# A change to a kernel

A Trainium2 kernel in Tile for eight cores. Each change is traced through the code before it is run; then its result is given, and at the end why.

## The inputs

From the reference program:

~~~python
D_MODEL = 1024
BATCH = 1
SEQ = 1024
DEPTH = 1
ATTN_WIDTH = D_MODEL // 2
ATTN_HEAD_DIM = 64
ATTN_QK_DIM = ATTN_HEAD_DIM // 2
ATTN_HEADS = ATTN_WIDTH // ATTN_HEAD_DIM
POOL_WIDTH = D_MODEL // 4
POOL_WINDOWS = (2, 4, 8, 16)
POOL_GROUPS = len(POOL_WINDOWS)
POOL_GROUP_DIM = POOL_WIDTH // POOL_GROUPS
CONV_WIDTH = D_MODEL // 4
CONV_GROUPS = 4
CONV_K = 3
MIX_WIDTH = ATTN_WIDTH + POOL_WIDTH + CONV_WIDTH
IN_WIDTH = 3 * ATTN_WIDTH + POOL_WIDTH + 3 * CONV_WIDTH
D_FF = ((8 * D_MODEL // 3 + 255) // 256) * 256
Q_BLOCK = 128
EPS = 1e-6
kernel_name = "hymba_style_diffattn_pool_shortconv_encoder"
_drawn_inputs = setup_float32
def setup_float32(seed: int = 0) -> dict:
    key = jax.random.key(0)
    ks = jax.random.split(key, 20)
    f32 = jnp.float32
    n = lambda k, shape, s: jax.random.normal(k, shape, f32) * s
    return {
        "x": n(ks[0], (BATCH, SEQ, D_MODEL), 1.0),
        "c": n(ks[1], (BATCH, D_MODEL), 1.0),
        "w_ada": n(ks[2], (DEPTH, D_MODEL, 6 * D_MODEL), D_MODEL ** -0.5),
        "b_ada": n(ks[3], (DEPTH, 6 * D_MODEL), 0.02),
        "g_mix": 1.0 + n(ks[4], (DEPTH, D_MODEL), 0.1),
        "w_in": n(ks[5], (DEPTH, D_MODEL, IN_WIDTH), D_MODEL ** -0.5),
        "lambda_q1": n(ks[6], (DEPTH, ATTN_QK_DIM), 0.1),
        "lambda_k1": n(ks[7], (DEPTH, ATTN_QK_DIM), 0.1),
        "lambda_q2": n(ks[8], (DEPTH, ATTN_QK_DIM), 0.1),
        "lambda_k2": n(ks[9], (DEPTH, ATTN_QK_DIM), 0.1),
        "g_subln": 1.0 + n(ks[10], (DEPTH, ATTN_WIDTH), 0.1),
        "w_pool": n(ks[11], (DEPTH, POOL_GROUPS, POOL_GROUP_DIM, POOL_GROUP_DIM), POOL_GROUP_DIM ** -0.5),
        "pool_scale": 1.0 + n(ks[12], (DEPTH, POOL_WIDTH), 0.1),
        "conv_w": n(ks[13], (DEPTH, CONV_K, CONV_WIDTH), 0.5),
        "w_out": n(ks[14], (DEPTH, MIX_WIDTH, D_MODEL), MIX_WIDTH ** -0.5),
        "g_ffn": 1.0 + n(ks[15], (DEPTH, D_MODEL), 0.1),
        "w_gate_up": n(ks[16], (DEPTH, D_MODEL, 2 * D_FF), D_MODEL ** -0.5),
        "w_down": n(ks[17], (DEPTH, D_FF, D_MODEL), D_FF ** -0.5),
        "g_final": 1.0 + n(ks[18], (D_MODEL,), 0.1),
    }
def setup_float32(seed=0):
    import zlib
    import numpy as np
    out = dict(_drawn_inputs(seed))
    spreads = {}
    factors = {'lambda_q1': 8.0, 'lambda_k1': 8.0, 'lambda_q2': 6.15, 'lambda_k2': 8.0}
    for name, (base, spread) in spreads.items():
        noise = np.random.default_rng([zlib.crc32(name.encode()), seed]).standard_normal(out[name].shape)
        drawn = base * np.exp(spread * noise) if base else spread * noise
        out[name] = __import__('jax').numpy.asarray(drawn.astype(out[name].dtype))
    for name, factor in factors.items():
        out[name] = (out[name] * factor).astype(out[name].dtype)
    return out
def setup_inputs():
    return {k: jnp.asarray(v).astype(jnp.bfloat16) for k, v in setup_float32(0).items()}
~~~

## The kernel

This version passes the check below.

~~~python
import contextlib
import numpy as np
import ml_dtypes
from concourse import bass, mybir
from concourse.libnrt import PhysicalAddress, logical_to_physical_core_id
from concourse.replica_groups import get_dma_mask_from_physical
BF = mybir.dt.bfloat16
F32 = mybir.dt.float32
AF = mybir.ActivationFunctionType
ALU = mybir.AluOpType
AX = mybir.AxisListType
ds = bass.ds
EPS = 1e-6
LAMBDA_INIT = 0.2
QSCALE = 32 ** -0.5
GROUPS = [list(range(8))]
A8 = ("core_a", "core_b", "hbm")
def input_shard_spec():
    return {
        "x": (None, A8, None),
        "c": (None, A8),
        "w_ada": (None, A8, None),
        "g_subln": (None, A8),
    }
def _tables():
    bf = ml_dtypes.bfloat16
    pos = np.arange(1024)
    blk, r = (pos // 128) * 128.0, (pos % 128) * 1.0
    one = np.ones(1024)
    aug = np.zeros((8, 5, 4, 1024))
    ct = np.zeros((8, 128, 128))
    edge = np.zeros((8, 128, 258))
    for h in range(8):
        s = 2.0 ** (-(h + 1))
        aug[h, :, 0] = [0 * one, -s * blk, -s * r, one, one]
        aug[h, :, 1] = [one, one, one, s * blk, s * r]
        aug[h, :, 2] = [one, -one, -one, -s * blk, -s * r]
        aug[h, :, 3] = aug[h, :, 0]
        k = np.arange(128)[:, None]
        q = np.arange(128)[None, :]
        ct[h] = -2.0 * s * np.maximum(0, k - q)
        edge[h, :, 0] = float(h > 0)
        edge[h, :, 1] = float(h < 7)
        t = h * 128 + np.arange(128)
        for g, w in enumerate((2, 4, 8, 16)):
            lo = np.clip(t - w // 2, 0, 1024)
            hi = np.clip(t + w - w // 2, 0, 1024)
            b = 64 * (g % 2)
            edge[h, b:b + 64, 2 + 128 * (g // 2):130 + 128 * (g // 2)] = 1.0 / (hi - lo)
    return dict(
        aug=aug.astype(bf), ct=ct.astype(bf),
        ident=np.eye(128).astype(bf), edge=edge.astype(np.float32),
    )
def kernel(tc, ins, outs):
    with contextlib.ExitStack() as es:
        _body(tc, ins, outs, es)
def _body(tc, ins, outs, es):
    nc = tc.nc
    T = {k: nc.inline_tensor(v, name="tab_" + k) for k, v in _tables().items()}
    x, w_in, w_ada = ins["x"][0], ins["w_in"][0], ins["w_ada"][0]
    w_out, w_gu, w_dn = ins["w_out"][0], ins["w_gate_up"][0], ins["w_down"][0]
    out = outs[0][0]
    PE, ACT, DVE, POOL, SP = nc.tensor, nc.scalar, nc.vector, nc.gpsimd, nc.sync
    SYNC = mybir.DependencyInfo(mybir.DependencyClass.Sync, mybir.DependencyReason.DATA)
    per = es.enter_context(tc.sbuf_pool(name="per", bufs=1))
    wk = es.enter_context(tc.sbuf_pool(name="wk", bufs=2))
    wts = es.enter_context(tc.sbuf_pool(name="wts", bufs=1))
    early = contextlib.ExitStack()
    ea = early.enter_context(tc.sbuf_pool(name="ea", bufs=1))
    mid = es.enter_context(tc.sbuf_pool(name="mid", bufs=1, side="right"))
    wpo = es.enter_context(tc.sbuf_pool(name="wpo", bufs=1, side="right"))
    attn = contextlib.ExitStack()
    at_ = attn.enter_context(tc.sbuf_pool(name="at_", bufs=1, side="right"))
    es.enter_context(tc.manual_schedule())
    ACT.preload_act_table_set("natural_log_exp_and_others")
    wz = per.tile([128, 512], BF, name="wz")
    DVE.memset(wz[:], 0.0)
    xo = per.tile([128, 1024], BF, name="xo")
    SP.dma_start(out=xo[:], in_=x)
    crow = per.tile([1, 128], BF, name="crow")
    SP.dma_start(out=crow[:], in_=ins["c"][:, :])
    ident = per.tile([128, 128], BF, name="ident")
    SP.dma_start(out=ident[:], in_=T["ident"][:, :])
    wa = ea.tile([128, 48, 128], BF, name="wa")
    adav = w_ada.rearrange("p (m c) -> p m c", c=128)
    SP.dma_start(out=wa[:, 0:16, :], in_=adav[:, 0:16, :])
    pid = SP.partition_id()
    pid_g = POOL.partition_id()
    G = ea.tile([128, 2, 10, 512], BF, name="G")
    Gv = G[:].rearrange("p a r (j c) -> p a r j c", c=128)
    for a in range(2):
        POOL.memset(Gv[:, a, 0, :, 120:128], 0.0)
        POOL.memset(Gv[:, a, 9, :, 0:8], 0.0)
    sm = per.tile([72, 128], BF, name="sm")
    for (o, n, src) in ((0, 48, ins["b_ada"][0]), (48, 8, ins["g_mix"][0]), (56, 8, ins["g_ffn"][0]),
                        (64, 6, ins["conv_w"][0].rearrange("k c -> (k c)")), (70, 2, ins["pool_scale"][0])):
        POOL.dma_start(out=sm[o:o + n, :], in_=src.rearrange("(a p) -> a p", p=128))
    wbd = mid.tile([128, 2, 128], BF, name="wbd")
    POOL.memset(wbd[:], 0.0)
    QK = at_.tile([128, 3, 1024], BF, name="QK")
    DVE.memset(QK[:].rearrange("p a b -> p (a b)").bitcast(F32), 0.0)
    nmt = [at_.tile([128, 128], BF, name=f"nm{b}") for b in range(2)]
    for b in range(2):
        DVE.memset(nmt[b][:], 0.0)
    KR = [slice(64 * p, 64 * p + 64) for p in range(2)]
    wr = ea.tile([128, 8, 192], BF, name="wr")
    for s in range(3):
        SP.dma_start(out=wr[:, :, s * 64:(s + 1) * 64],
                     in_=w_in[:, ds(pid * 64 + s * 512, 64)].rearrange("(j p) c -> p j c", p=128))
    for p in range(2):
        SP.dma_start(out=QK[64 * p + 32:64 * p + 37, :], in_=T["aug"][ds(pid, 1), :, 0:3, :].rearrange("o a b c -> (o a) b c"))
    CT = at_.tile([128, 128], BF, name="CT")
    SP.dma_start(out=CT[:], in_=T["ct"][ds(pid, 1)].rearrange("o a c -> (o a) c"))
    lv = per.tile([128, 4, 32], BF, name="lv")
    for i, nm in enumerate(("lambda_q1", "lambda_k1", "lambda_q2", "lambda_k2")):
        SP.dma_start(out=lv[:, i, :], in_=ins[nm][0].partition_broadcast(128))
    gb = per.tile([128, 64], BF, name="gb")
    SP.dma_start(out=gb[:], in_=ins["g_subln"][0].partition_broadcast(128))
    edge = mid.tile([128, 258], F32, name="edge")
    SP.dma_start(out=edge[:], in_=T["edge"][ds(pid, 1)].rearrange("o a b -> (o a) b"))
    for g in range(4):
        b = 64 * (g % 2)
        SP.dma_start(out=wbd[b:b + 64, g // 2, b:b + 64], in_=ins["w_pool"][0, g])
    bulk, issued = [], []
    wpc = wpo.tile([128, 8, 1024], BF, name="wpc", offset=0)
    wo = wpo.tile([128, 8, 1024], BF, name="wo", offset=16384)
    NT = [(i * 512, 512) for i in range(5)] + [(2560, 256)]
    NF = len(NT)
    gsrc = w_gu.rearrange("(j p) c -> p j c", p=128)
    wg, wd = {}, {}
    def q_wpc(o):
        bulk.append(lambda: SP.dma_start(out=wpc[:, :, o:o + 256], in_=w_in[:, 1536 + o:1792 + o].rearrange("(j p) c -> p j c", p=128)))
    q_wpc(0)
    for h in range(2):
        bulk.append(lambda h=h: SP.dma_start(out=wa[:, 16 + 16 * h:32 + 16 * h, :], in_=adav[:, 16 + 16 * h:32 + 16 * h, :]))
    for o in (256, 512, 768):
        q_wpc(o)
    for h in range(4):
        bulk.append(lambda h=h: SP.dma_start(out=wo[:, 2 * h:2 * h + 2, :], in_=w_out[256 * h:256 * h + 256, :].rearrange("(j p) c -> p j c", p=128)))
    def q_gu(pool, i):
        def go(b, h):
            o, n = NT[i]
            if i not in wg:
                wg[i] = pool().tile([128, 2, 8, n], BF, name=f"wg{i}")
            return SP.dma_start(out=wg[i][:, b, 4 * h:4 * h + 4], in_=gsrc[:, 4 * h:4 * h + 4, 2816 * b + o:2816 * b + o + n])
        for b in range(2):
            for h in range(2):
                bulk.append(lambda b=b, h=h: go(b, h))
    def q_dn(i):
        def go(h):
            o, n = NT[i]
            nj = n // 128
            if i not in wd:
                wd[i] = (pools["late1"].tile([128, nj, 1024], BF, name=f"wd{i}") if i < 4 else
                         wpo.tile([128, nj, 1024], BF, name=f"wd{i}", offset=20480 + 8192 * (i - 4)))
            s = slice(h * nj // 2, (h + 1) * nj // 2)
            return SP.dma_start(out=wd[i][:, s], in_=w_dn[o + s.start * 128:o + s.stop * 128, :].rearrange("(j p) c -> p j c", p=128))
        for h in range(2):
            bulk.append(lambda h=h: go(h))
    pools = {}
    for i in range(NF):
        q_gu((lambda: wts) if i < 4 else (lambda: pools["late2"]) if i == 4 else (lambda: pools["late1"]), i)
        if i > 0:
            q_dn(i - 1)
    q_dn(NF - 1)
    gfb = per.tile([128, 1024], BF, name="gfb")
    bulk.append(lambda: SP.dma_start(out=gfb[:], in_=ins["g_final"][:].partition_broadcast(128)))
    def pump(n, after=None):
        for _ in range(min(n, len(bulk))):
            d = bulk.pop(0)()
            if len(issued) >= 3:
                tc.add_manual_dep(d.ins, issued[-3].ins.name, SYNC, reason="pace")
            if after is not None:
                tc.add_manual_dep(d.ins, after.ins.name, SYNC, reason="gate")
                after = None
            issued.append(d)
    eps = per.tile([128, 1], F32, name="eps")
    DVE.memset(eps[:], EPS)
    one11 = per.tile([1, 1], BF, name="one11")
    DVE.memset(one11[:], 1.0)
    vaug = at_.tile([128, 8, 2, 65], BF, name="vaug")
    DVE.memset(vaug[:, :, :, 64:65], 1.0)
    def rsqrt(dst, ss, n, tag, bias=eps):
        ln = wk.tile([128, dst.shape[1]], F32, name="ln", tag="ln" + tag)
        ACT.activation(out=ln[:], in_=ss, func=AF.Ln, bias=bias[:], scale=1.0 / n)
        return ACT.activation(out=dst, in_=ln[:], func=AF.Exp, scale=-0.5)
    xoT = per.tile([128, 8, 128], BF, name="xoT")
    madA = ea.tile([128, 8, 16], F32, name="madA")
    madB = per.tile([128, 8, 32], F32, name="madB")
    mpA = per.tile([128, 16], F32, name="mpA")
    mpB = per.tile([128, 32], F32, name="mpB")
    smT = per.tile([128, 72], F32, name="smT")
    modsA = per.tile([128, 16], F32, name="modsA")
    modsB = per.tile([128, 32], F32, name="modsB")
    A1 = per.tile([128, 8], F32, name="A1")
    A2 = per.tile([128, 8], F32, name="A2")
    sh1b = per.tile([128, 8], BF, name="sh1b")
    ps = es.enter_context(tc.psum_pool(name="ps", bufs=1))
    BK = 2048
    pst = ps.tile([128, 512], F32, name="pst", offset=0)
    tp = [ps.tile([128, 4, 128], BF, name=f"tp{a}", offset=(1 + a) * BK) for a in range(2)]
    smp = ps.tile([128, 72], BF, name="smp", offset=3 * BK)
    pq = [ps.tile([128, 512], F32, name=f"pq{h}", offset=(4 + h) * BK) for h in range(2)]
    pvb = ps.tile([128, 64], F32, name="pvb", offset=3 * BK)
    pv = ps.tile([128, 8, 64], F32, name="pv", offset=6 * BK)
    def warm(pt, n):
        for _ in range(n):
            PE.matmul(pt[:], lhsT=wz[:, 0:128], rhs=wz[:], start=True, stop=True)
    dmy = ps.tile([128, 512], F32, name="dmy", offset=7 * BK)
    warm(dmy, 5)
    PE.matmul(pst[:, 0:1], lhsT=crow[:], rhs=one11[:], start=True, stop=True)
    warm(dmy, 2)
    ce = per.tile([128, 1], F32, name="ce")
    cact = per.tile([128, 1], BF, name="cact")
    ss = per.tile([128, 2], F32, name="ss")
    sst = per.tile([128, 1], F32, name="sst")
    rs = per.tile([128, 1], F32, name="rs")
    junk = wk.tile([128, 1024], BF, name="junk", bufs=1)
    xs = wk.tile([128, 1024], BF, name="xs", bufs=1)
    ACT.activation(out=junk[:, 0:512], in_=xo[:, 0:512], func=AF.Square, accum_out=ss[:, 0:1])
    DVE.scalar_tensor_tensor(out=junk[:, 512:1024], in0=xo[:, 512:1024], scalar=1.0, in1=xo[:, 512:1024],
                             op0=ALU.mult, op1=ALU.mult, accum_out=ss[:, 1:2])
    DVE.tensor_tensor(out=sst[:], in0=ss[:, 0:1], in1=ss[:, 1:2], op=ALU.add)
    rsqrt(rs[:], sst[:], 1024, "x")
    ACT.activation(out=ce[:], in_=pst[:, 0:1], func=AF.Exp, scale=-1.0)
    for h in range(2):
        DVE.tensor_scalar(out=xs[:, h * 512:(h + 1) * 512], in0=xo[:, h * 512:(h + 1) * 512], scalar1=rs[:], scalar2=None, op0=ALU.mult)
    DVE.tensor_scalar(out=ce[:], in0=ce[:], scalar1=1.0, scalar2=None, op0=ALU.add)
    DVE.reciprocal(out=ce[:], in_=ce[:])
    DVE.tensor_tensor(out=cact[:], in0=pst[:, 0:1], in1=ce[:], op=ALU.mult)
    for j in range(8):
        PE.transpose(out=tp[j // 4][:, j % 4, :], in_=xs[:, j * 128:(j + 1) * 128], identity=ident[:])
    for m in range(16):
        PE.matmul(pst[:, 16 + m:17 + m], lhsT=wa[:, m, :], rhs=cact[:], start=True, stop=True)
    warm(dmy, 2)
    PE.transpose(out=smp[:], in_=sm[:], identity=ident[0:72, 0:72])
    warm(dmy, 3)
    DVE.tensor_copy(out=xoT[:, 0:4, :], in_=tp[0][:])
    ACT.copy(out=xoT[:, 4:8, :], in_=tp[1][:])
    DVE.tensor_copy(out=mpA[:], in_=pst[:, 16:32])
    ACT.copy(out=smT[:], in_=smp[:])
    with tc.collective(replica_groups=GROUPS, shared_outs=[madA[:], G[:, 0, 1:9, :], G[:, 1, 1:9, 0:256], G[:, 1, 1:9, 256:512]], sems=4) as cc:
        s0, s1, s2, s3 = cc.sems
        pat = "R p f -> S p R f"
        i0 = cc.remote_dma_broadcast_einops(madA[:], mpA[:], remote_sem=s0, repeat=pat)
        i1 = cc.remote_dma_broadcast_einops(G[:, 0, 1:9, :], xoT[:, 0:4, :].rearrange("p a b -> p (a b)"), remote_sem=s1, repeat=pat)
        i2 = cc.remote_dma_broadcast_einops(G[:, 1, 1:9, 0:256], xoT[:, 4:6, :].rearrange("p a b -> p (a b)"), remote_sem=s2, repeat=pat)
        i3 = cc.remote_dma_broadcast_einops(G[:, 1, 1:9, 256:512], xoT[:, 6:8, :].rearrange("p a b -> p (a b)"), remote_sem=s3, repeat=pat)
        cc.wait_inc(s0, i0, acquire=[madA[:]])
        cc.wait_inc(s1, i1, acquire=[G[:, 0, 1:9, :]])
        cc.wait_inc(s2, i2, acquire=[G[:, 1, 1:9, 0:256]])
        cc.wait_inc(s3, i3, acquire=[G[:, 1, 1:9, 256:512]])
    DVE.tensor_reduce(out=modsA[:], in_=madA[:].rearrange("p r m -> p m r"), axis=AX.X, op=ALU.add)
    DVE.tensor_tensor(out=modsA[:], in0=modsA[:], in1=smT[:, 0:16], op=ALU.add)
    DVE.scalar_tensor_tensor(out=A1[:], in0=modsA[:, 8:16], scalar=1.0, in1=smT[:, 48:56], op0=ALU.add, op1=ALU.mult)
    gate = DVE.tensor_copy(out=sh1b[:], in_=modsA[:, 0:8])
    pump(10, after=gate)
    ws = ea.tile([128, 8, 192], BF, name="ws")
    for j in range(8):
        if j % 5 < 3:
            DVE.tensor_scalar(out=ws[:, j, :], in0=wr[:, j, :], scalar1=A1[:, j:j + 1], scalar2=None, op0=ALU.mult)
        else:
            ACT.activation(out=ws[:, j, :], in_=wr[:, j, :], func=AF.Copy, scale=A1[:, j:j + 1])
    for j in range(8):
        PE.matmul(pst[:, 64:65], lhsT=wr[:, j, 0:128], rhs=sh1b[:, j:j + 1], start=(j == 0), stop=(j == 7))
    for j in range(8):
        PE.matmul(pvb[:], lhsT=sh1b[:, j:j + 1].to_broadcast([128, 128]), rhs=wr[:, j, 128:192], start=(j == 0), stop=(j == 7))
    warm(dmy, 2)
    qkb = per.tile([128, 1], F32, name="qkb")
    qkbs = per.tile([128, 1], F32, name="qkbs")
    vb = per.tile([128, 64], F32, name="vb")
    vbl = per.tile([128, 64], F32, name="vbl")
    DVE.tensor_copy(out=qkb[:], in_=pst[:, 64:65])
    DVE.tensor_scalar(out=qkbs[:], in0=qkb[:], scalar1=QSCALE, scalar2=None, op0=ALU.mult)
    DVE.tensor_copy(out=vb[:], in_=pvb[:])
    hown = mid.tile([128, 8, 144], BF, name="hown")
    for j in range(8):
        DVE.tensor_scalar(out=hown[:, j, 8:136], in0=xoT[:, j, :], scalar1=A1[:, j:j + 1], scalar2=modsA[:, j:j + 1],
                          op0=ALU.mult, op1=ALU.add)
    lp = per.tile([128, 2, 32], F32, name="lp")
    ls = per.tile([128, 2], F32, name="ls")
    neglam = per.tile([128, 1], F32, name="neglam")
    gbs = per.tile([128, 64], F32, name="gbs")
    lv2 = lv[:].rearrange("p (a b) f -> p a b f", b=2)
    DVE.tensor_tensor(out=lp[:], in0=lv2[:, :, 0, :], in1=lv2[:, :, 1, :], op=ALU.mult)
    DVE.tensor_reduce(out=ls[:], in_=lp[:], axis=AX.X, op=ALU.add)
    def qk(j0, j1, h):
        for j in range(j0, j1):
            last = PE.matmul(pq[h][:], lhsT=ws[:, j, 0:128], rhs=Gv[:, j // 4, 1 + 4 * h:5 + 4 * h, j % 4, :],
                             start=(j == 0), stop=(j == 7), skip_group_check=True)
        return last
    qk(0, 4, 1)
    qk(0, 4, 0)
    qk(4, 6, 1)
    qk(4, 6, 0)
    qk(6, 8, 1)
    qk(6, 8, 0)
    halo = mid.tile([128, 8, 2, 8], BF, name="halo")
    for a in range(2):
        js = slice(4 * a, 4 * a + 4)
        POOL.tensor_copy(out=halo[:, js, 0, :], in_=Gv[:, a, ds(pid_g, 1), :, 120:128].rearrange("p o j c -> p (o j) c"))
        POOL.tensor_copy(out=halo[:, js, 1, :], in_=Gv[:, a, ds(pid_g + 2, 1), :, 0:8].rearrange("p o j c -> p (o j) c"))
    hv = halo[:].rearrange("p j s c -> p j (s c)")
    POOL.tensor_tensor(out=hv, in0=hv, in1=A1[:].unsqueeze(2).to_broadcast([128, 8, 16]), op=ALU.mult)
    POOL.tensor_tensor(out=hv, in0=hv, in1=modsA[:, 0:8].unsqueeze(2).to_broadcast([128, 8, 16]), op=ALU.add)
    for e in range(2):
        POOL.tensor_scalar(out=hown[:, :, 136 * e:136 * e + 8], in0=halo[:, :, e, :], scalar1=edge[:, e:e + 1],
                           scalar2=None, op0=ALU.mult)
    def groups(p):
        return slice(64 * p, 64 * p + 32), slice(64 + 32 * p, 96 + 32 * p), slice(32 * p, 32 * p + 32)
    def evac_q(h, p, a, b):
        D, RK, RQ = groups(p)
        ACT.activation(out=QK[D, 0, h * 512 + a:h * 512 + b], in_=pq[h][RQ, a:b], func=AF.Identity, bias=qkbs[RQ, :], scale=QSCALE)
    def evac_k(h, p):
        D, RK, RQ = groups(p)
        sl = slice(h * 512, (h + 1) * 512)
        if h == 1:
            ACT.activation(out=QK[D, 1, sl], in_=pq[h][RK, :], func=AF.Identity, bias=qkb[RK, :])
        else:
            DVE.tensor_scalar(out=QK[D, 1, sl], in0=pq[h][RK, :], scalar1=qkb[RK, :], scalar2=None, op0=ALU.add)
        POOL.tensor_copy(out=QK[D, 2, sl], in_=QK[D, 1, sl])
    for p in range(2):
        evac_q(1, p, 384, 512)
    for h in (1, 0):
        for p in range(2):
            evac_k(h, p)
    ACT.activation(out=ls[:], in_=ls[:], func=AF.Exp)
    for p in range(2):
        evac_q(1, p, 0, 384)
    for p in range(2):
        evac_q(0, p, 0, 512)
    DVE.scalar_tensor_tensor(out=neglam[:], in0=ls[:, 1:2], scalar=-LAMBDA_INIT, in1=ls[:, 0:1],
                             op0=ALU.add, op1=ALU.subtract)
    POOL.tensor_scalar(out=vbl[:], in0=vb[:], scalar1=neglam[:], scalar2=None, op0=ALU.mult)
    POOL.tensor_tensor(out=vb[:], in0=vb[:], in1=vbl[:], op=ALU.add)
    POOL.tensor_scalar(out=gbs[:], in0=gb[:], scalar1=1.0 - LAMBDA_INIT, scalar2=None, op0=ALU.mult)
    def vproj(i0, i1):
        for i in range(i0, i1):
            for j in range(8):
                PE.matmul(pv[:, i, :], lhsT=Gv[:, j // 4, 1 + i, j % 4, :], rhs=ws[:, j, 128:192],
                          start=(j == 0), stop=(j == 7))
    xf = xs[:].bitcast(F32)
    asend = per.tile([128, 8, 64], BF, name="asend")
    arecv = per.tile([128, 8, 64], BF, name="arecv")
    mixT = per.tile([128, 8, 128], BF, name="mixT")
    gt1b = per.tile([128, 1024], BF, name="gt1b")
    gt2b = per.tile([128, 1024], BF, name="gt2b")
    AT = at_.tile([128, 8, 64], F32, name="AT")
    asq = per.tile([128, 8], F32, name="asq")
    ars = per.tile([128, 8], F32, name="ars")
    mb = per.tile([128, 32], BF, name="mb")
    up = mid.tile([128, 2, 144], F32, name="up")
    cv = mid.tile([128, 2, 3, 144], F32, name="cv")
    yc = mid.tile([128, 2, 128], F32, name="yc")
    Stiles = {}
    red = {}
    PT = {}
    def S(t, h):
        qt = 7 - t
        s = Stiles[t, h] = ps.tile([128, 2, 512], F32, name="S", offset=0, bufs=2)
        qs = slice(qt * 128, (qt + 1) * 128)
        a, b = h * 512, (h + 1) * 512
        d0, d1 = qt * 128, (qt + 1) * 128
        e, z = min(b, d0), max(a, d1)
        diag = a <= d0 < b
        for k0, k1, slot, dg in ((a, e, 1, False), (z, b, 2, False), (d0, d1 if diag else d0, 1, True)):
            if k0 < k1:
                for p in range(2):
                    PE.matmul(s[:, p, k0 - a:k1 - a], lhsT=QK[KR[p], 0, qs], rhs=QK[KR[p], slot, k0:k1], start=True, stop=not dg)
        if diag:
            for p in range(2):
                PE.matmul(s[:, p, d0 - a:d1 - a], lhsT=CT[:], rhs=ident[:], start=False, stop=True)
    def mx(t, h, maps=slice(0, 2)):
        if t not in red:
            red[t] = wk.tile([128, 2, 2], F32, name="red")
        DVE.tensor_reduce(out=red[t][:, maps, h], in_=Stiles[t, h][:, maps], axis=AX.X, op=ALU.max)
    nms = {}
    def nmax(t, p0=0, p1=2):
        nms[t] = nmt[t % 2]
        DVE.tensor_reduce(out=nms[t][:, 32 + 64 * p0:64 * p1 - 31:64], in_=red[t][:, p0:p1, :], axis=AX.X, op=ALU.max, negate=True)
    OB = {}
    def ob():
        if not OB:
            OB[0] = ps.tile([128, 512], F32, name="OB", offset=7 * BK)
        return OB[0]
    Qm = {}
    def mr(t):
        qt = 7 - t
        PE.matmul(ob()[:, 260:388], lhsT=ident[:], rhs=QK[:, 0, qt * 128:(qt + 1) * 128], start=True, stop=False)
        PE.matmul(ob()[:, 260:388], lhsT=nms[t][:], rhs=ident[:], start=False, stop=True)
    def mrc(t, R=slice(0, 128)):
        if t not in Qm:
            Qm[t] = at_.tile([128, 128], BF, name="Qm", bufs=2)
        ACT.copy(out=Qm[t][R, :], in_=ob()[R, 260:388])
    ST = {}
    def st(t, g, maps=(0, 1)):
        qt = 7 - t
        for p in maps:
            ST[t, g, p] = ps.tile([128, 4, 128], F32, name="ST", offset=4 * BK, bufs=3)
        for ki in range(4):
            kt = 4 * g + ki
            ks = slice(kt * 128, (kt + 1) * 128)
            for p in maps:
                PE.matmul(ST[t, g, p][:, ki, :], lhsT=QK[KR[p], 2 if kt > qt else 1, ks], rhs=Qm[t][KR[p], :],
                          start=True, stop=(kt != qt))
            if kt == qt:
                for p in maps:
                    PE.matmul(ST[t, g, p][:, ki, :], lhsT=ident[:], rhs=CT[:], start=False, stop=True)
    def ex(t, g, maps=(0, 1)):
        if t not in PT:
            PT[t] = at_.tile([128, 2, 8, 128], BF, name="PT", bufs=2)
        for p in maps:
            ACT.activation(out=PT[t][:, p, 4 * g:4 * g + 4, :], in_=ST.pop((t, g, p))[:], func=AF.Exp)
    def pvm(t, p):
        o = 130 * (t % 2)
        for kt in range(8):
            PE.matmul(ob()[:, o + 65 * p:o + 65 * p + 65], lhsT=PT[t][:, p, kt, :], rhs=vaug[:, kt, p, :],
                      start=(kt == 0), stop=(kt == 7))
        if p == 1:
            PT.pop(t)
    OS = {}
    def oc(t):
        o = 130 * (t % 2)
        OS[t] = wk.tile([128, 2, 65], F32, name="OS", bufs=3)
        ACT.copy(out=OS[t][:].rearrange("q p c -> q (p c)"), in_=ob()[:, o:o + 130])
    def comb(t):
        O = ob()[:, 130 * (t % 2):130 * (t % 2) + 130].rearrange("q (p c) -> q p c", p=2)
        rc = wk.tile([128, 2], F32, name="rc")
        DVE.reciprocal(out=rc[:], in_=O[:, :, 64])
        yield
        tt = wk.tile([128, 64], F32, name="tt")
        DVE.scalar_tensor_tensor(out=tt[:], in0=O[:, 0, 0:64], scalar=rc[:, 0:1], in1=vb[:], op0=ALU.mult, op1=ALU.add)
        yield
        DVE.scalar_tensor_tensor(out=AT[:, 7 - t, :], in0=O[:, 1, 0:64], scalar=rc[:, 1:2], in1=tt[:], op0=ALU.mult, op1=ALU.add)
        yield
        jk = wk.tile([128, 64], F32, name="jk")
        DVE.scalar_tensor_tensor(out=jk[:], in0=AT[:, 7 - t, :], scalar=1.0, in1=AT[:, 7 - t, :], op0=ALU.mult, op1=ALU.mult,
                                 accum_out=asq[:, 7 - t:8 - t])
        yield
    SQ = at_.tile([128, 6, 64], F32, name="SQ")
    def comb_pool(t):
        O = OS.pop(t)
        rc = wk.tile([128, 2], F32, name="rc")
        DVE.reciprocal(out=rc[:], in_=O[:, :, 64])
        POOL.tensor_scalar(out=AT[:, 7 - t, :], in0=O[:, 0, 0:64], scalar1=rc[:, 0:1], scalar2=None, op0=ALU.mult)
        v = wk.tile([128, 64], F32, name="cmb")
        POOL.tensor_scalar(out=v[:], in0=O[:, 1, 0:64], scalar1=rc[:, 1:2], scalar2=None, op0=ALU.mult)
        POOL.tensor_tensor(out=v[:], in0=v[:], in1=vb[:], op=ALU.add)
        POOL.tensor_tensor(out=AT[:, 7 - t, :], in0=AT[:, 7 - t, :], in1=v[:], op=ALU.add)
        POOL.tensor_tensor(out=SQ[:, 4 - t, :], in0=AT[:, 7 - t, :], in1=AT[:, 7 - t, :], op=ALU.mult)
    def squares(a, b):
        DVE.tensor_reduce(out=asq[:, a:b], in_=SQ[:, a - 3:b - 3, :], axis=AX.X, op=ALU.add)
    def subln(a, b):
        n = b - a
        sc = xf[:, 0:64 * n].rearrange("p (n f) -> p n f", f=64)
        DVE.tensor_tensor(out=sc, in0=AT[:, a:b, :], in1=ars[:, a:b].unsqueeze(2).to_broadcast([128, n, 64]), op=ALU.mult)
        return DVE.tensor_tensor(out=asend[:, a:b, :], in0=sc, in1=gbs[:].unsqueeze(1).to_broadcast([128, n, 64]), op=ALU.mult)
    pada = {}
    def ada(m0, m1):
        if not pada:
            pada[0] = ob()[:, 388:420]
        for m in range(m0, m1):
            PE.matmul(pada[0][:, m:m + 1], lhsT=wa[:, 16 + m, :], rhs=cact[:], start=True, stop=True)
    def ada_send():
        ACT.copy(out=mpB[:], in_=pada[0])
        with tc.collective(replica_groups=GROUPS, shared_outs=[madB[:]], sems=1) as cc:
            inc = cc.remote_dma_broadcast_einops(madB[:], mpB[:], remote_sem=cc.sems[0], repeat="R p f -> S p R f")
            cc.wait_inc(cc.sems[0], inc, acquire=[madB[:]])
    mt = xf[:, 0:128].rearrange("p (a b) -> p a b", b=32)
    def mods():
        POOL.tensor_tensor(out=mt, in0=madB[:, 0:4], in1=madB[:, 4:8], op=ALU.add)
        POOL.tensor_tensor(out=mt[:, 0:2], in0=mt[:, 0:2], in1=mt[:, 2:4], op=ALU.add)
        POOL.tensor_tensor(out=modsB[:], in0=mt[:, 0], in1=mt[:, 1], op=ALU.add)
        POOL.tensor_tensor(out=modsB[:], in0=modsB[:], in1=smT[:, 16:48], op=ALU.add)
        POOL.tensor_copy(out=mb[:], in_=modsB[:])
        POOL.tensor_tensor(out=A2[:], in0=modsB[:, 16:24], in1=smT[:, 56:64], op=ALU.mult)
        POOL.tensor_tensor(out=A2[:], in0=A2[:], in1=smT[:, 56:64], op=ALU.add)
    def rows(pt, m0, n):
        for m in range(n):
            PE.transpose(out=pt[:, m * 128:(m + 1) * 128], in_=mb[:, m0 + m:m0 + m + 1].to_broadcast([128, 128]), identity=ident[:])
    s2t = mid.tile([128, 2, 143], F32, name="s2t")
    s4t = mid.tile([128, 2, 141], F32, name="s4t")
    s8t = mid.tile([128, 137], F32, name="s8t")
    s16t = mid.tile([128, 129], F32, name="s16t")
    dT = mid.tile([128, 2, 128], BF, name="dT")
    def f_pool():
        POOL.tensor_tensor(out=s2t[:], in0=up[:, :, 0:143], in1=up[:, :, 1:144], op=ALU.add)
        POOL.tensor_tensor(out=s4t[:], in0=s2t[:, :, 0:141], in1=s2t[:, :, 2:143], op=ALU.add)
        POOL.tensor_tensor(out=s8t[:], in0=s4t[:, 1, 0:137], in1=s4t[:, 1, 4:141], op=ALU.add)
        POOL.tensor_tensor(out=s16t[:], in0=s8t[:, 0:129], in1=s8t[:, 8:137], op=ALU.add)
        tot = [s2t[0:64, 0, 7:135], s4t[64:128, 0, 6:134], s8t[0:64, 4:132], s16t[64:128, 0:128]]
        for g in range(4):
            P = slice(64 * (g % 2), 64 * (g % 2) + 64)
            m_ = wk.tile([128, 128], F32, name="m_")
            c0 = 2 + 128 * (g // 2)
            POOL.tensor_tensor(out=m_[P, :], in0=tot[g], in1=edge[P, c0:c0 + 128], op=ALU.mult)
            POOL.tensor_tensor(out=dT[P, g // 2, :], in0=m_[P, :], in1=up[P, g // 2, 8:136], op=ALU.subtract)
    def conv():
        u = wk.tile([128, 2, 144], F32, name="u", bufs=1)
        DVE.tensor_tensor(out=u[:], in0=cv[:, :, 1, :], in1=cv[:, :, 0, :], op=ALU.mult)
        for t in range(2):
            ACT.activation(out=yc[:, t, :], in_=u[:, t, 7:135], func=AF.Copy, scale=smT[:, 64 + t:65 + t])
        for k in (1, 2):
            for t in range(2):
                DVE.scalar_tensor_tensor(out=yc[:, t, :], in0=u[:, t, 7 + k:135 + k], scalar=smT[:, 64 + 2 * k + t:65 + 2 * k + t],
                                         in1=yc[:, t, :], op0=ALU.mult, op1=ALU.add)
        DVE.tensor_tensor(out=mixT[:, 6:8, :], in0=yc[:], in1=cv[:, :, 2, 8:136], op=ALU.mult)
    def f_wbd():
        pt = ps.tile([128, 256], F32, name="wbp", offset=4 * BK)
        for t in range(2):
            PE.matmul(pt[:, t * 128:(t + 1) * 128], lhsT=wbd[:, t, :], rhs=dT[:, t, :], start=True, stop=True)
        yield
        for t in range(2):
            ACT.activation(out=mixT[:, 4 + t, :], in_=pt[:, t * 128:(t + 1) * 128], func=AF.Copy, scale=smT[:, 70 + t:71 + t])
    pcv = {}
    def pcm(t, n):
        if t not in pcv:
            pcv[t] = ps.tile([128, 3, 144], F32, name=f"pcv{t}", offset=(3 - t) * BK)
        m = (6, 4, 2)[n] + t
        for j in range(8):
            PE.matmul(pcv[t][:, n, :], lhsT=wpc[:, j, m * 128:(m + 1) * 128], rhs=hown[:, j, :], start=(j == 0), stop=(j == 7))
    def scale_out(j, eng=DVE):
        eng.tensor_tensor(out=wo[:, j, :], in0=wo[:, j, :], in1=gt1b[:], op=ALU.mult)
    pcu = ps.tile([128, 2, 144], F32, name="pcu", offset=5 * BK)
    def pcum(m):
        for j in range(8):
            PE.matmul(pcu[:, m, :], lhsT=wpc[:, j, m * 128:(m + 1) * 128], rhs=hown[:, j, :], start=(j == 0), stop=(j == 7))
    vproj(0, 4)
    S(0, 1)
    S(0, 0)
    vproj(4, 6)
    pcum(0)
    mx(0, 1, slice(0, 1))
    mx(0, 0, slice(0, 1))
    nmax(0, 0, 1)
    mr(0)
    mrc(0, slice(0, 64))
    mx(0, 1, slice(1, 2))
    mx(0, 0, slice(1, 2))
    nmax(0, 1, 2)
    pcum(1)
    st(0, 0, (0,))
    S(1, 1)
    ACT.copy(out=up[:], in_=pcu[:])
    f_pool()
    ex(0, 0, (0,))
    mr(0)
    mrc(0, slice(64, 128))
    vproj(6, 8)
    S(1, 0)
    st(0, 0, (1,))
    ada(0, 16)
    ACT.copy(out=vaug[:, :, 0, 0:64], in_=pv[:])
    ex(0, 0, (1,))
    ACT.activation(out=vaug[:, :, 1, 0:64], in_=pv[:], func=AF.Copy, scale=neglam[:])
    for t in range(8):
        if t > 0:
            mr(t)
            mrc(t)
            ex(t - 1, 1, (1,))
            if t < 7:
                S(t + 1, 0)
        if t < 7:
            mx(t + 1, 1)
            mx(t + 1, 0)
            nmax(t + 1)
        if t > 0:
            st(t, 0)
            ex(t, 0)
        if t < 6:
            S(t + 2, 1)
        if t == 7:
            squares(4, 8)
            rsqrt(ars[:, 4:8], asq[:, 4:8], 64, "a")
            pcm(0, 0)
        if t > 0:
            pvm(t - 1, 0)
            pvm(t - 1, 1)
        if t == 0:
            ada(16, 32)
            ada_send()
        if 0 < t < 6:
            oc(t - 1)
        st(t, 1)
        ex(t, 1, (0,))
        if t == 1:
            early.close()
            pools["late1"] = es.enter_context(tc.sbuf_pool(name="late1", bufs=1, reuse_waits="tile"))
            pump(11)
        if 1 < t < 7:
            comb_pool(t - 2)
        if t == 3:
            mods()
        if t == 6:
            grow = ps.tile([128, 1024], BF, name="grow", offset=0)
            rows(grow, 0, 8)
            for _ in comb(5):
                pass
        if t == 7:
            for h in range(2):
                DVE.tensor_copy(out=gt1b[:, 512 * h:512 * h + 512], in_=grow[:, 512 * h:512 * h + 512])
            for k in (2, 3, 6, 7):
                scale_out(k, POOL)
            pcm(0, 1)
    for k in (4, 5):
        scale_out(k)
    for _ in comb(6):
        pass
    squares(3, 4)
    subln(4, 8)
    ex(7, 1, (1,))
    rsqrt(ars[:, 1:4], asq[:, 1:4], 64, "a")
    pcm(0, 2)
    pvm(7, 0)
    pvm(7, 1)
    for _ in f_wbd():
        pass
    PARTS = ((0, 512), (512, 256), (768, 256))
    py = [ps.tile([128, w], F32, name=f"py{h}", offset=h * BK) for h, (c, w) in enumerate(PARTS)]
    def out_proj(lhs, rhs, h, start=False, stop=False):
        c, w = PARTS[h]
        PE.matmul(py[h][:], lhsT=lhs, rhs=rhs[:, c:c + w], start=start, stop=stop, skip_group_check=True)
    ACT.copy(out=cv[:, 0], in_=pcv[0][:])
    for _ in comb(7):
        pass
    rsqrt(ars[:, 0:1], asq[:, 0:1], 64, "a")
    subln(1, 4)
    sent = DVE.scalar_tensor_tensor(out=asend[:, 0, :], in0=AT[:, 0, :], scalar=ars[:, 0:1], in1=gbs[:], op0=ALU.mult, op1=ALU.mult)
    for n in range(3):
        pcm(1, n)
    for h in range(3):
        out_proj(ident[:], xo, h, start=True)
    attn.close()
    pools["late2"] = es.enter_context(tc.sbuf_pool(name="late2", bufs=1, side="right", reuse_waits="tile"))
    with tc.collective(replica_groups=GROUPS, shared_outs=[arecv[:]], sems=1) as cc:
        inc = cc.remote_dma_broadcast_einops(arecv[:], asend[:], remote_sem=cc.sems[0], rearrange="R p S f -> S p R f")
        cc.wait_inc(cc.sems[0], inc, acquire=[arecv[:]])
    h2T = xoT
    pa = ps.tile([128, 4, 128], BF, name="pa", offset=4 * BK)
    dm = ps.tile([128, 512], F32, name="dmy2", offset=4 * BK)
    prow = [ps.tile([128, 512], BF, name=f"prow{h}", offset=(5 + h) * BK) for h in range(2)]
    av = arecv[:].rearrange("p r f -> p (r f)")
    pump(100, after=sent)
    ACT.copy(out=cv[:, 1], in_=pcv[1][:])
    for k in (0, 1):
        scale_out(k)
    conv()
    s1v = per.tile([128, 3], F32, name="s1v")
    for h in range(2):
        rows(prow[h], 24 + 4 * h, 4)
        ACT.copy(out=gt2b[:, h * 512:(h + 1) * 512], in_=prow[h][:])
    for h in range(3):
        out_proj(mixT[:, 4, :], wo[:, 4, :], h)
    warm(ps.tile([128, 512], F32, name="dmy3", offset=7 * BK), 6)
    for j in range(4):
        PE.transpose(out=pa[:, j, :], in_=av[:, j * 128:(j + 1) * 128], identity=ident[:])
    for h in range(3):
        out_proj(mixT[:, 5, :], wo[:, 5, :], h)
    for j in (0, 2):
        ACT.copy(out=mixT[:, j:j + 2, :], in_=pa[:, j:j + 2, :])
    for h in range(3):
        for j in (0, 1, 2, 3, 7, 6):
            out_proj(mixT[:, j, :], wo[:, j, :], h, stop=(j == 6))
        jk2 = wk.tile([128, 1024], BF, name="junk", bufs=1)
        w = PARTS[h][1]
        ACT.activation(out=jk2[:, 0:w], in_=py[h][:], func=AF.Square, accum_out=s1v[:, h:h + 1])
    x1h = wpo.tile([128, 1024], BF, name="x1h", offset=0)
    pre = per.tile([128, 2], F32, name="pre")
    r1 = per.tile([128, 1], F32, name="r1")
    dr = per.tile([128, 128], BF, name="dr")
    def fold(sv):
        DVE.tensor_tensor(out=pre[:, 0:1], in0=sv[:, 0:1], in1=sv[:, 1:2], op=ALU.add)
        DVE.tensor_scalar(out=pre[:, 1:2], in0=pre[:, 0:1], scalar1=1.0 / 1024, scalar2=EPS, op0=ALU.mult, op1=ALU.add)
    DVE.tensor_copy(out=x1h[:, 0:512], in_=py[0][:])
    fold(s1v)
    DVE.tensor_copy(out=x1h[:, 512:768], in_=py[1][:])
    DVE.tensor_copy(out=x1h[:, 768:1024], in_=py[2][:])
    rsqrt(r1[:], s1v[:, 2:3], 1024, "1", bias=pre[:, 1:2])
    ACT.activation(out=dr[:], in_=ident[:], func=AF.Copy, scale=r1[:])
    warm(dm, 3)
    pa2 = [ps.tile([128, 4, 128], F32, name=f"pa2{b}", offset=(3 + 4 * b) * BK) for b in range(2)]
    for j in range(8):
        PE.matmul(pa2[j % 2][:, j // 2, :], lhsT=x1h[:, j * 128:(j + 1) * 128], rhs=dr[:], start=True, stop=True)
    warm(dm, 2)
    for j in range(8):
        b, k = j % 2, j // 2
        if b == 0:
            DVE.tensor_scalar(out=h2T[:, j, :], in0=pa2[b][:, k, :], scalar1=A2[:, j:j + 1], scalar2=modsB[:, 8 + j:9 + j],
                              op0=ALU.mult, op1=ALU.add)
        else:
            ACT.activation(out=h2T[:, j, :], in_=pa2[b][:, k, :], func=AF.Identity, scale=A2[:, j:j + 1],
                           bias=modsB[:, 8 + j:9 + j])
    ACT.preload_act_table_set("silu_and_others")
    pgu = [[ps.tile([128, 4, 128], F32, name=f"pgu{b}{i}", offset=(4 + 2 * i + b) * BK) for b in range(2)] for i in range(2)]
    pd = py
    aT = {}
    def gateup(i):
        o, n = NT[i]
        nj = n // 128
        t = pgu[i % 2]
        for b in range(2):
            for f in range(nj):
                for j in range(8):
                    for bb in (((0, 1) if b == 0 else ()) if i == 0 and f == 0 else (b,)):
                        PE.matmul(t[bb][:, f, :], lhsT=wg[i][:, bb, j, f * 128:(f + 1) * 128], rhs=h2T[:, j, :],
                                  start=(j == 0), stop=(j == 7))
        sg = wk.tile([128, 4, 128], F32, name="sg")
        ACT.activation(out=sg[:, 0:nj], in_=t[0][:, 0:nj], func=AF.Silu)
        aT[i] = wk.tile([128, 4, 128], BF, name="aT", bufs=3)
        for k in {2: (0,), 3: (1, 2), 4: (3,), 5: (4, 5)}.get(i, ()):
            scale_dn(k)
        DVE.tensor_tensor(out=aT[i][:, 0:nj], in0=t[1][:, 0:nj], in1=sg[:, 0:nj], op=ALU.mult)
    def scale_dn(i):
        nj = NT[i][1] // 128
        for a in range(0, nj, 2):
            DVE.tensor_tensor(out=wd[i][:, a:a + 2], in0=wd[i][:, a:a + 2],
                              in1=gt2b[:].unsqueeze(1).to_broadcast([128, 2, 1024]), op=ALU.mult)
    def down(i, h):
        c, w = PARTS[h]
        nj = NT[i][1] // 128
        for j in range(nj):
            PE.matmul(pd[h][:], lhsT=aT[i][:, j, :], rhs=wd[i][:, j, c:c + w],
                      start=False, stop=(i == NF - 1 and j == nj - 1), skip_group_check=True)
    for i in range(NF):
        gateup(i)
        if i >= 2:
            for h in range(3):
                down(i - 2, h)
    ACT.preload_act_table_set("natural_log_exp_and_others")
    ev = [wpo.tile([128, 7, 256], BF, name=f"ev{q}", offset=4096 * q) for q in range(4)]
    evs = wpo.tile([128, 4, 256], BF, name="evs", offset=16384)
    xg = [gt1b[:].bitcast(F32), mixT[:].rearrange("p a b -> p (a b)").bitcast(F32)]
    s2v = per.tile([128, 3], F32, name="s2v")
    for h, (c, w) in enumerate(PARTS):
        down(NF - 2, h)
        down(NF - 1, h)
        jk2 = wk.tile([128, 1024], BF, name="junk", bufs=1)
        ACT.activation(out=jk2[:, 0:w], in_=pd[h][:], func=AF.Square, accum_out=s2v[:, h:h + 1])
        if h < 2:
            DVE.tensor_tensor(out=xg[h][:, 0:w], in0=pd[h][:], in1=gfb[:, c:c + w], op=ALU.mult)
    r2 = per.tile([128, 1], F32, name="r2")
    fold(s2v)
    rsqrt(r2[:], s2v[:, 2:3], 1024, "1", bias=pre[:, 1:2])
    c, w = PARTS[2]
    DVE.tensor_tensor(out=xg[1][:, 256:512], in0=pd[2][:], in1=gfb[:, c:c + w], op=ALU.mult)
    for q in range(4):
        part = xg[q // 2][:, (q % 2) * 256:(q % 2) * 256 + 256]
        if q % 2 == 0:
            DVE.tensor_scalar(out=evs[:, q, :], in0=part, scalar1=r2[:], scalar2=None, op0=ALU.mult)
        else:
            ACT.activation(out=evs[:, q, :], in_=part, func=AF.Copy, scale=r2[:])
    with tc.collective(replica_groups=GROUPS, shared_outs=[e[:] for e in ev], sems=4) as cc:
        for arm in tc.SwitchCoreId([mybir.EngineType.Pool], n=128):
            r = arm.logical % 8
            phys = [logical_to_physical_core_id(arm.logical - r + k, arm.node_id_4) for k in range(8)]
            masks = [get_dma_mask_from_physical(p, phys[0]) for p in phys]
            root = PhysicalAddress.from_phys(phys[0], node_id=arm.node_id_4)
            if r == 0:
                cc.wait_entry_barrier(synchronizes=[e[:] for e in ev])
                for q in range(4):
                    cc.wait_inc(cc.sems[q], sum(bin(m).count("1") for m in masks[1:]), acquire=[ev[q][:]])
            else:
                for q in range(4):
                    cc.remote_dma(ev[q][:, r - 1, :], evs[:, q, :], remote_sem=cc.sems[q], pid=root.pnc,
                                  routing_id=root.rid, dma_engine_mask=masks[r])
    for q in (0, 2):
        SP.dma_start(out=out[0:128, q * 256:q * 256 + 512].rearrange("p (q f) -> p q f", q=2), in_=evs[:, q:q + 2, :], cond=(pid == 0))
    for q in range(4):
        SP.dma_start(out=out[128:1024, q * 256:(q + 1) * 256].rearrange("(r p) f -> p r f", p=128), in_=ev[q][:], cond=(pid == 0))
~~~

## The check

Each version is built for the chip and then run in the instruction-level simulator with its race detector on. The run must end, and the outputs must be finite and agree with the reference within bounds. A version can fail by a data race, a semaphore race, a deadlock, NaN or inf, wrong values, a read of memory that it has not written, or a refusal by the build. The simulator fills memory that was never written with NaN and refuses most reads of bytes that still belong to an earlier tile. Tile gives a tile its slot at its first write; tiles of one tag take their slots in the order in which the code first writes them, while other ready work may be reordered; a deadlock over slots is found when the kernel is built.

## Change 1, to the kernel above

~~~diff
--- before.py
+++ after.py
@@ -353,6 +353,7 @@
     cv = mid.tile([128, 2, 3, 144], F32, name="cv")
     yc = mid.tile([128, 2, 128], F32, name="yc")
     Stiles = {}
+    HALF = [slice(64 * h, 64 * h + 64) for h in (0, 1, 1, 0)]
     red = {}
     PT = {}
     def S(t, h):
@@ -368,8 +369,9 @@
                 for p in range(2):
                     PE.matmul(s[:, p, k0 - a:k1 - a], lhsT=QK[KR[p], 0, qs], rhs=QK[KR[p], slot, k0:k1], start=True, stop=not dg)
         if diag:
-            for p in range(2):
-                PE.matmul(s[:, p, d0 - a:d1 - a], lhsT=CT[:], rhs=ident[:], start=False, stop=True)
+            for i in range(4):
+                p, H = i % 2, HALF[i]
+                PE.matmul(s[:, p, d0 - a:d1 - a], lhsT=CT[H, :], rhs=ident[H, :], start=False, stop=(i > 1))
     def mx(t, h, maps=slice(0, 2)):
         if t not in red:
             red[t] = wk.tile([128, 2, 2], F32, name="red")
@@ -404,8 +406,10 @@
                 PE.matmul(ST[t, g, p][:, ki, :], lhsT=QK[KR[p], 2 if kt > qt else 1, ks], rhs=Qm[t][KR[p], :],
                           start=True, stop=(kt != qt))
             if kt == qt:
-                for p in maps:
-                    PE.matmul(ST[t, g, p][:, ki, :], lhsT=ident[:], rhs=CT[:], start=False, stop=True)
+                for i in range(4):
+                    p, H = i % 2, HALF[i]
+                    if p in maps:
+                        PE.matmul(ST[t, g, p][:, ki, :], lhsT=ident[H, :], rhs=CT[H, :], start=False, stop=(i > 1))
     def ex(t, g, maps=(0, 1)):
         if t not in PT:
             PT[t] = at_.tile([128, 2, 8, 128], BF, name="PT", bufs=2)
~~~

### Trace

1. The hunks.
 - Hunk 1: adds `HALF`, four partition slices in the order 0:64, 64:128, 64:128, 0:64.
 - Hunk 2, in `S`: the two K=128 matmuls `CT[:]` × `ident[:]` become four K=64 matmuls into `s[:, p, ...]`, with p = 0,1,0,1 and stop on i=2,3. It touches the S tile, offset 0, bufs=2, two banks per slot.
 - Hunk 3, in `st`: the same split with `ident[H, :]` × `CT[H, :]` into `ST[t, g, p]`, filtered by `maps`. It touches tag ST at 4*BK, bufs=3, one bank each.

2. Values first. Is the whole sum still formed? For p=0, i=0 takes rows 0–63 and i=2 rows 64–127; for p=1, i=1 takes 64–127 and i=3 takes 0–63. Each map gets both halves once. CT.T @ ident split over the contraction adds to CT.T, and ident.T @ CT adds to CT. The halves of each element are its value and zero, so the value is intact. Closed by `p, H = i % 2, HALF[i]`.

3. Flags. The diagonal piece of `S` starts with `start=True, stop=not dg`, so stop is False; i=0,1 keep the group open and i=2,3 close it, one per map. No other `start=True` falls in either bank between these lines, so the has_written bits survive. In `st`, the next ki's `start=True` comes after the closes in issue order.

4. Operands. `CT` and `ident` are [128,128] BF; both operands of a call begin at the same partition, 0 or 64, and K is 64. M=128 and N=128 fit one bank. `CT` is loaded by `SP.dma_start(out=CT[:], ...)`, `ident` likewise. `HALF` is defined before any call of `S`. No space is added.

5. Does `maps` drop a half? Single-map calls are `st(0, 0, (0,))` and `st(0, 0, (1,))`: t=0, qt=7, g=0, kt 0..3, so the branch never runs. Every diagonal call has both maps.

6. Row tiles. Before the change, which banks does each row tile write? `QK[KR[p], ...]` uses rows 0–63 for p=0 and 64–127 for p=1. In `S`, p picks a separate 2 KiB bank, since [2,512] F32 is 2048 bytes per p; in `st`, each p has its own tile. So rows 0–63 only wrote map 0's bank and rows 64–127 only map 1's. The old K=128 diagonal matmul used both row halves and so shared rows with every neighbour.

7. First trip, `S(0, 1)`: t=0, qt=7, h=1, a=512, d0=896, diag true. PE order, taking slot 0 (banks 0 and 1):
 - main p0: rows 0–63, bank 0; main p1: rows 64–127, bank 1
 - i=0: rows 0–63, bank 0
 - i=1: rows 64–127, bank 1
 - i=2: rows 64–127, bank 0
 - i=3: rows 0–63, bank 1
 i=0 and i=2 write the same 128 columns of bank 0, all four quadrants, from different row tiles; i=1 and i=3 do so in bank 1.

8. Does anything order i=0 before i=2? i=2 follows i=1 on the same rows, but i=1 shares neither rows nor bank with i=0. The Trainium skill's TensorE page says matmuls start and end in program order, which makes i=0 end before i=1, so the 0,1,1,0 order plausibly spaces the writes by one 128-column stream. Yet its PSUM page says different row tiles may not access one bank at the same time and that software must synchronize them, and it records a collision error at four or more columns. Here there are 128 columns. Program order on the queue is the only relation; Tile gives two TensorE instructions queue order only, which does not suffice across row tiles. No semaphore and no manual dependency stands between the lines.

9. Middle trip, `st(4, 0)`: qt=3, ki=3, banks A and B of ST: i=0 A rows 0–63, i=2 A rows 64–127, the same conflict. At t=5, qt=2, ki=2 is followed by ki=3, p0: rows 0–63 into A, after i=2's rows 64–127 in A, again unsynchronized. Last trip, `st(7, 0)`: qt=0, ki=0, same pairs. Every diagonal block repeats it.

10. Readers: `mx`, `ex` depend on the tiles' writers, the new matmuls included; Tile tracks them. That part holds.

11. Weighing: arithmetic, flags, operands and space all hold. What is left is the pair i=0/i=2 in one bank from different row tiles, met first in `S(0, 1)`. The spacing by issue order could satisfy a checker that credits in-order completion, which is the main path to a pass. The forecast is a PSUM bank conflict between unordered writes.

Verdict before the run: it fails with a data race (chance of passing: 27 in 100).

### Result

The version failed with a data race.

~~~text
concourse.bass_interp.WorkerRaceCondition: Worker process crashed during simulation: 1 (exit code 1), 2 (exit code 1), 3 (exit code 1), 4 (exit code 1), 5 (exit code 1), 6 (exit code 1), 7 (exit code 1), 8 (exit code 1)
Worker 1 raised bass_rust.PsumBankConflict: PSUM bank conflict (core 0): PE WRITE(S_434) and the earlier PE WRITE(S_434) both use PSUM bank 0, partitions 0-31, and nothing orders them: the earlier instruction is PE instruction #218 and engine PE is only synchronized with PE instructions through #140. PSUM collision: two Tensor Engine matmuls from different row tiles (stationary operands at SBUF partitions 0 and 64, tiling mode 64x128) write the same PSUM bank quadrant (partitions 0-127 and 0-127) without ordering. The PE array runs different row tiles of one tiling mode concurrently; on trn2 t [cut]
Prior Instruction I-439 :  PE Matmult out=[dt.float32@S_434_set+384:[[1024, 128], [1, 128]]] in=[dt.bfloat16@ident_124_set:[[128, 64], [1, 128]], dt.bfloat16@CT_157_set:[[128, 64], [1, 128]]] start_tensor_calc=False stop_tensor_calc=False tile_size=(64, 128) tile_position=(0, 0) ldweights=False  layer=timed_kernel
Current Instruction I-441 :  PE Matmult out=[dt.float32@S_434_set+384:[[1024, 128], [1, 128]]] in=[dt.bfloat16@ident_124_set+8192:[[128, 64], [1, 128]], dt.bfloat16@CT_157_set+8192:[[128, 64], [1, 128]]] start_tensor_calc=False stop_tensor_calc=True tile_size=(64, 128) tile_position=(64, 0) ldweights=False  layer=timed_kernel
Prior Instruction Traceback:
File "kernel.py", line 56, in kernel
_body(tc, ins, outs, es)
File "kernel.py", line 533, in _body
S(0, 1)
File "kernel.py", line 374, in S
PE.matmul(s[:, p, d0 - a:d1 - a], lhsT=CT[H, :], rhs=ident[H, :], start=False, stop=(i > 1))
Current Instruction Traceback:
File
~~~

## Trying a fix

Steps 7 and 8 found it: I-439 is i=0 and I-441 is i=2 of `S(0, 1)`, row tiles 0 and 64 in bank 0, with PE synchronized only through #140. Each second half needs a completion wait; step 9's later `ki` write is mended by issuing the diagonal block last.

~~~diff
--- before.py
+++ after.py
@@ -370,7 +370,11 @@
                     PE.matmul(s[:, p, k0 - a:k1 - a], lhsT=QK[KR[p], 0, qs], rhs=QK[KR[p], slot, k0:k1], start=True, stop=not dg)
         if diag:
+            half = {}
             for i in range(4):
                 p, H = i % 2, HALF[i]
-                PE.matmul(s[:, p, d0 - a:d1 - a], lhsT=CT[H, :], rhs=ident[H, :], start=False, stop=(i > 1))
+                m = PE.matmul(s[:, p, d0 - a:d1 - a], lhsT=CT[H, :], rhs=ident[H, :], start=False, stop=(i > 1))
+                if p in half:
+                    tc.add_manual_dep(m.ins, half[p].ins.name, SYNC, reason="rowtile")
+                half[p] = m
     def mx(t, h, maps=slice(0, 2)):
         if t not in red:
@@ -400,5 +404,5 @@
         for p in maps:
             ST[t, g, p] = ps.tile([128, 4, 128], F32, name="ST", offset=4 * BK, bufs=3)
-        for ki in range(4):
+        for ki in sorted(range(4), key=lambda k: 4 * g + k == qt):
             kt = 4 * g + ki
             ks = slice(kt * 128, (kt + 1) * 128)
@@ -407,8 +411,12 @@
                           start=True, stop=(kt != qt))
             if kt == qt:
+                half = {}
                 for i in range(4):
                     p, H = i % 2, HALF[i]
                     if p in maps:
-                        PE.matmul(ST[t, g, p][:, ki, :], lhsT=ident[H, :], rhs=CT[H, :], start=False, stop=(i > 1))
+                        m = PE.matmul(ST[t, g, p][:, ki, :], lhsT=ident[H, :], rhs=CT[H, :], start=False, stop=(i > 1))
+                        if p in half:
+                            tc.add_manual_dep(m.ins, half[p].ins.name, SYNC, reason="rowtile")
+                        half[p] = m
     def ex(t, g, maps=(0, 1)):
         if t not in PT:
~~~

Each second half waits for the first half of its map, and so for the earlier main matmuls in that bank. With the diagonal block last in `st`, only readers follow its halves, and no later `start=True` clears the bits. No space is added. The main risk is that a Sync dependency between two PE instructions is dropped in favour of queue order, which would leave the same message. Chance of passing: 70 in 100.

The patched version failed with a data race.

~~~text
concourse.bass_interp.WorkerRaceCondition: Worker process crashed during simulation: 1 (exit code 1), 7 (exit code 1)
Worker 1 raised bass_rust.PsumBankConflict: PSUM bank conflict (core 0): PE WRITE(S_434) and the earlier PE WRITE(S_434) both use PSUM bank 0, partitions 0-31, and nothing orders them: the earlier instruction is PE instruction #218 and engine PE is only synchronized with PE instructions through #140. PSUM collision: two Tensor Engine matmuls from different row tiles (stationary operands at SBUF partitions 0 and 64, tiling mode 64x128) write the same PSUM bank quadrant (partitions 0-127 and 0-127) without ordering. The PE array runs different row tiles of one tiling mode concurrently; on trn2 t [cut]
[cut]
~~~

### A second try, on top of the first

The run shows that the first cause was right and the patch fell short. The message again names `S_434`, bank 0, the earlier PE instruction #218 and synchronization only through #140, so the Sync dependency from one PE matmul to another added no wait; the rest is cut. #140 is the last matmul of `qk(6, 8, 1)`, at two instructions a matmul, and #218 is i=0; PE learned of #140 through the engine that evacuated `pq[1]`. PE is thus credited with its own completions when another engine relays them. The repair supplies that relay: after i=1 a DVE `memset` of `one11`, whose only reader is long past, waits for i=1, and i=2 waits for it. i=0 and the main matmuls are earlier on PE, i=3 later, so one relay serves both maps. `st` has the same pairs and gets the same.

~~~diff
--- before.py
+++ after.py
@@ -355,4 +355,11 @@
     Stiles = {}
     HALF = [slice(64 * h, 64 * h + 64) for h in (0, 1, 1, 0)]
+    hop = {}
+    def relay(i, m):
+        if i == 1:
+            hop[0] = DVE.memset(one11[:], 1.0)
+            tc.add_manual_dep(hop[0].ins, m.ins.name, SYNC, reason="rowtile")
+        if i == 2:
+            tc.add_manual_dep(m.ins, hop[0].ins.name, SYNC, reason="rowtile")
     red = {}
     PT = {}
@@ -370,11 +377,7 @@
                     PE.matmul(s[:, p, k0 - a:k1 - a], lhsT=QK[KR[p], 0, qs], rhs=QK[KR[p], slot, k0:k1], start=True, stop=not dg)
         if diag:
-            half = {}
             for i in range(4):
                 p, H = i % 2, HALF[i]
-                m = PE.matmul(s[:, p, d0 - a:d1 - a], lhsT=CT[H, :], rhs=ident[H, :], start=False, stop=(i > 1))
-                if p in half:
-                    tc.add_manual_dep(m.ins, half[p].ins.name, SYNC, reason="rowtile")
-                half[p] = m
+                relay(i, PE.matmul(s[:, p, d0 - a:d1 - a], lhsT=CT[H, :], rhs=ident[H, :], start=False, stop=(i > 1)))
     def mx(t, h, maps=slice(0, 2)):
         if t not in red:
@@ -411,12 +414,8 @@
                           start=True, stop=(kt != qt))
             if kt == qt:
-                half = {}
                 for i in range(4):
                     p, H = i % 2, HALF[i]
                     if p in maps:
-                        m = PE.matmul(ST[t, g, p][:, ki, :], lhsT=ident[H, :], rhs=CT[H, :], start=False, stop=(i > 1))
-                        if p in half:
-                            tc.add_manual_dep(m.ins, half[p].ins.name, SYNC, reason="rowtile")
-                        half[p] = m
+                        relay(i, PE.matmul(ST[t, g, p][:, ki, :], lhsT=ident[H, :], rhs=CT[H, :], start=False, stop=(i > 1)))
     def ex(t, g, maps=(0, 1)):
         if t not in PT:
~~~

Both edges now cross engines, as the gate in `pump` does, so real waits should appear on DVE and on PE. Each relay waits only for earlier program lines, so it closes no cycle, and it reuses `one11`, so no space is added. The diagonal block stays last in `st`, with only readers after its halves. The risks are a manual wait left out when the matmul is split from its weight load, or a further row-tile pair hidden so far. Chance of passing: 80 in 100.

The patched version passed the check.

The pass bears out that a wait relayed by DVE orders the two halves, where the first try's claim "Each second half waits for the first half of its map" did not hold. It cures the fault, though not run on a chip. It makes i=2 wait until i=1 has completed and moves the diagonal block in `st`; neither the reordering nor the relay in `st` was tested alone.

## Why change 1 failed

The rule is the Trainium skill's PSUM page's: different row tiles of one tiling mode must not write one bank and 32-partition quadrant at the same time, and software has to order them. Before the change each diagonal matmul was one K=128 instruction across all rows, so within the life of one `S` or `ST` tile no bank was written by both 64-row tiles. The three `ST` slots do pass from one map to the other, but only after the tile's reader is done.

A chip may be exposed too: that page measured error 1004 at four or more fp32 columns per matmul, and here there are 128. Whether i=1 in between would space the two apart was not run.

The trace in hindsight. Steps 7 and 8 decided it, and they hold. The open doubt in step 8, whether the 0,1,1,0 order with in-order completion satisfies the checker, is settled: it does not. The conflicts that step 9 names for `st(4, 0)`, its t=5 case and `st(7, 0)` were never reported, since both failing runs stopped in `S(0, 1)`. In the patched version the relay orders the halves there, and the diagonal block comes last in its group, so no later `ki` writes after it.

To carry over. When matmuls use only part of the rows, as when a K=128 accumulating matmul is split into K=64 halves, check for each PSUM bank and 32-partition quadrant which row tiles write it; two different row tiles of one tiling mode there need ordering beyond issue order on TensorE, and a manual dependency between two TensorE instructions did not supply it here, while one relayed through another engine did.
